# A change to a kernel

A Trainium2 kernel in Tile for eight cores. Each change is traced through the code before it is run; then its result is given, and at the end why.

## The inputs

From the reference program:

~~~python
D_MODEL = 1024
BATCH = 1
SEQ = 1024
DEPTH = 1
MIX_WIDTH = D_MODEL
SGU_GROUPS = 4
SGU_CH = D_MODEL // 8
SGU_WIDTH = SGU_GROUPS * SGU_CH
CHUNK = 128
DIFF_HEADS = 4
DIFF_QK_DIM = D_MODEL // 16
DIFF_V_DIM = 2 * DIFF_QK_DIM
DIFF_QK_WIDTH = DIFF_HEADS * 2 * DIFF_QK_DIM
DIFF_WIDTH = DIFF_HEADS * DIFF_V_DIM
Q_BLOCK = 128
IN_WIDTH = 2 * SGU_WIDTH + 2 * DIFF_QK_WIDTH + DIFF_WIDTH
MEM_LEN = 256
MEM_HEADS = 4
MEM_HEAD_DIM = D_MODEL // MEM_HEADS
MEM_WIDTH = MEM_HEADS * MEM_HEAD_DIM
N_GROUPS = 4
EXPERTS_PER_GROUP = 8
N_EXPERTS = N_GROUPS * EXPERTS_PER_GROUP
TOP_K = 2
D_EXPERT = D_MODEL // 2
EXPERT_BLOCK = 128
RMS_EPS = 1e-6
LN_EPS = 1e-5
kernel_name = "hymba_sgu_diffattn_alibi_memxattn_hmoe"
~~~

The reference program's inputs, by name, type and shape, before any split over the cores:

~~~text
x: bfloat16 [1, 1024, 1024]
mem: bfloat16 [1, 256, 1024]
norm_mix: bfloat16 [1, 1024]
w_in: bfloat16 [1, 1024, 2560]
sgu_ln_g: bfloat16 [1, 4, 128]
sgu_ln_b: bfloat16 [1, 4, 128]
sgu_w: bfloat16 [1, 4, 128, 128]
sgu_b: bfloat16 [1, 4, 128]
lambda_q1: bfloat16 [1, 64]
lambda_k1: bfloat16 [1, 64]
lambda_q2: bfloat16 [1, 64]
lambda_k2: bfloat16 [1, 64]
diff_subln: bfloat16 [1, 128]
w_out: bfloat16 [1, 1024, 1024]
norm_xq: bfloat16 [1, 1024]
norm_mem: bfloat16 [1, 1024]
w_q_mem: bfloat16 [1, 1024, 1024]
w_kv_mem: bfloat16 [1, 1024, 2048]
w_o_mem: bfloat16 [1, 1024, 1024]
norm_ffn: bfloat16 [1, 1024]
w_router_group: bfloat16 [1, 1024, 4]
b_router_group: bfloat16 [1, 4]
w_router_expert: bfloat16 [1, 1024, 32]
b_router_expert: bfloat16 [1, 32]
w_gate: bfloat16 [1, 32, 1024, 512]
w_up: bfloat16 [1, 32, 1024, 512]
w_down: bfloat16 [1, 32, 512, 1024]
norm_final: bfloat16 [1024]
~~~

## The kernel

This version passes the check below. Parts that the changes do not touch are left out, as marked.

~~~python
import numpy as np
import concourse.bass as bass
import concourse.tile as tile
from concourse import mybir
from contextlib import ExitStack
from concourse.replica_groups import get_cc_xor_peer_info
F32 = mybir.dt.float32
BF = mybir.dt.bfloat16
F16 = mybir.dt.float16
I32 = mybir.dt.int32
ACT = mybir.ActivationFunctionType
ALU = mybir.AluOpType
AX = mybir.AxisListType
ENG = mybir.EngineType
G8 = [list(range(8))]
C = 24
C0 = 16
C1 = C - C0
A2A = "R p S f -> S p R f"
def input_shard_spec():
    a = ("core_a", "core_b", "hbm")
    return {"x": (None, a, None)}
def kernel(tc, ins, outs):
    with tc.manual_schedule(engines={ENG.PE, ENG.Activation, ENG.DVE, ENG.Pool, ENG.SP}):
        body(tc, ins, outs)
def body(tc, ins, outs):
    nc = tc.nc
    with ExitStack() as es:
        cst = es.enter_context(tc.sbuf_pool(name="cst", bufs=1))
# ... lines 30 to 34 left out
        def k4(shape, dt, name):
            return pA.tile(shape, dt, tag="k4", bufs=3, name=name)
        def ps(shape=(128, 512), dt=F32):
            return psp.tile(list(shape), dt, tag="ps", bufs=8, name="pst")
        def small(shape, dt=F32, name="sm"):
            return act.tile(list(shape), dt, name=name)
        def load(dst, src, after=None, **kw):
            d = nc.sync.dma_start(out=dst, in_=src, **kw)
            if after is not None:
                tc.add_manual_dep(d.ins, after.ins.name,
                                  mybir.DependencyInfo(mybir.DependencyClass.Sync, mybir.DependencyReason.DATA), reason="pace")
            return d
        dummy = cst.tile([128, 1], F32, name="dummy")
        def mark():
            return nc.gpsimd.memset(dummy[:], 0.0)
        def bigw(name):
            return wts.tile([128, 8, 1024], BF, tag="bigw", bufs=4, name=name)
        def w8(name, shape):
            return wts.tile(shape, BF, tag="w8", bufs=3, name=name)
        x = pA.tile([128, 1024], BF, name="x")
        load(x[:], ins["x"][0])
        gmx = cst.tile([8, 128], BF, name="gmx")
# ... lines 57 to 59 left out
        gl = cst.tile([29, 128], BF, name="gl")
        sgw = wts.tile([128, 4, 128], BF, name="sgw")
        lng = pA.tile([128, 512], BF, name="lng")
        lnb = pA.tile([128, 512], BF, name="lnb")
        lamv = pA.tile([128, 4, 64], BF, name="lamv")
# ... lines 65 to 83 left out
        w_kv = wts.tile([128, 8, 256], BF, name="w_kv")
# ... lines 85 to 89 left out
        wz = cst.tile([128, 128], BF, name="wz")
        nc.vector.memset(wz[:], 0.0)
        junk = act.tile([128, 1024], BF, name="junk")
        nc.scalar.activation(junk[:, 0:1], wz[:, 0:1], ACT.Square)
        idf = cst.tile([128, 128], F32, name="idf")
        nc.gpsimd.memset(idf[:], 1.0)
        nc.gpsimd.affine_select(out=idf[:], in_=idf[:], compare_op=ALU.is_equal, fill=0.0, base=0,
                                pattern=[[-1, 128]], channel_multiplier=1)
        mhalf = cst.tile([128, 4], F32, name="mhalf")
        nc.gpsimd.memset(mhalf[:], -0.5)
        idb = cst.tile([128, 128], BF, name="idb")
        nc.vector.tensor_copy(idb[:], idf[:])
        onesb = cst.tile([128, 128], BF, name="onesb")
        nc.gpsimd.memset(onesb[:], 1.0)
        idh = cst.tile([128, 128], F16, name="idh")
        nc.vector.tensor_copy(idh[:], idf[:])
# ... lines 106 to 110 left out
        pc = cst.tile([128, 4], F32, name="pc")
# ... lines 112 to 114 left out
        tri = cst.tile([128, 128], BF, name="tri")
# ... lines 116 to 118 left out
        ioc_i = cst.tile([128, C], I32, name="ioc_i")
        nc.gpsimd.iota(ioc_i[:], pattern=[[1, C]], base=1, channel_multiplier=0)
        ioc = cst.tile([128, C], F32, name="ioc")
        nc.gpsimd.tensor_copy(ioc[:], ioc_i[:])
        def powm(out, in_, eps, more=None):
            n = out.free_size() if callable(out.free_size) else out.free_size
            if more is None:
                nc.gpsimd.tensor_scalar(out=out, in0=in_, scalar1=eps, scalar2=None, op0=ALU.add)
            else:
                nc.gpsimd.tensor_scalar(out=out, in0=in_, scalar1=more, scalar2=eps, op0=ALU.add, op1=ALU.add)
            nc.gpsimd.tensor_tensor(out=out, in0=out, in1=mhalf[:, 0:n], op=ALU.pow)
        def warm(n, w=128):
            p = ps()
            for _ in range(n):
                nc.tensor.matmul(p[:, :w], wz[:, 0:128], wz[:, :w], start=True, stop=True)
        def sq(src, n, ms):
            nc.scalar.activation(junk[:, :src.shape[-1]], src, ACT.Square, scale=float(n) ** -0.5, accum_out=ms)
        def mm(out, pairs, start=True, stop=True, chk=False):
            n = len(pairs)
            for i, (l, r) in enumerate(pairs):
                nc.tensor.matmul(out, l, r, start=(start and i == 0), stop=(stop and i == n - 1), skip_group_check=chk)
        def split(hi, lo, src):
            nc.scalar.copy(hi, src)
            nc.vector.tensor_tensor(out=lo, in0=src, in1=hi, op=ALU.subtract)
        def gsplit(hi, lo, src, g):
            nc.scalar.activation(hi, src, ACT.Copy, scale=g)
            nc.vector.scalar_tensor_tensor(out=lo, in0=src, scalar=g, in1=hi, op0=ALU.mult, op1=ALU.subtract)
        def banked(out, make, g, mid=None, dt=F32):
            pp = [ps((128, 512 if dt == F32 else 1024), dt) for _ in range(4)]
            sl = [pp[k % 4][:, 128 * (k // 4):128 * (k // 4) + 128] for k in range(8)]
            for q in range(2):
                for k in range(4 * q, 4 * q + 4):
                    make(k, sl[k])
                if q and mid:
                    mid()
                for k in range(4 * q, 4 * q + 4):
                    gsplit(out[0][:, k], out[1][:, k], sl[k], g[:, k:k + 1])
        def hilo(name):
            return (act.tile([128, 8, 128], BF, tag="hlh", bufs=2, name=name + "h"),
                    act.tile([128, 8, 128], BF, tag="hll", bufs=2, name=name + "l"))
        def diag_pool(r, name):
            dh = pA.tile([128, 128], BF, tag="dh", bufs=2, name=name + "h")
            dl = pA.tile([128, 128], BF, tag="dl", bufs=2, name=name + "l")
            df = pA.tile([128, 128], F32, tag="df", name=name + "f")
            nc.gpsimd.tensor_scalar(out=df[:], in0=idf[:], scalar1=r, scalar2=None, op0=ALU.mult)
            nc.gpsimd.tensor_copy(dh[:], df[:])
            nc.gpsimd.tensor_tensor(out=dl[:], in0=df[:], in1=dh[:], op=ALU.subtract)
            return dh[:], dl[:]
        def diag(r, name):
            dh = pA.tile([128, 128], BF, tag="dh", bufs=2, name=name + "h")
            dl = pA.tile([128, 128], BF, tag="dl", bufs=2, name=name + "l")
            nc.vector.tensor_scalar(out=dh[:], in0=idf[:], scalar1=r, scalar2=None, op0=ALU.mult)
            nc.vector.scalar_tensor_tensor(out=dl[:], in0=idf[:], scalar=r, in1=dh[:], op0=ALU.mult, op1=ALU.subtract)
            return dh[:], dl[:]
# ... lines 173 to 175 left out
        gTm = cst.tile([128, 8], F32, name="gTm")
# ... lines 177 to 180 left out
        def x_turn(q):
            for k in range(4 * q, 4 * q + 4):
                nc.tensor.transpose(xsl[k], x[:, 128 * k:128 * k + 128], idb[:])
            for k in range(4 * q, 4 * q + 4):
                gsplit(hT[0][:, k], hT[1][:, k], xsl[k], gTm[:, k:k + 1])
# ... lines 186 to 188 left out
        def qk_mm(k):
            for t in range(2):
                for b, (p, off) in enumerate(((pq, 0), (pk, 512))):
                    for h in range(4):
                        nc.tensor.matmul(p[:, 128 * h:128 * h + 128], w_qk[:, k, off + 128 * h:off + 128 * h + 128], hT[t][:, k],
                                         start=(k == 0 and t == 0 and h == 0), stop=(k == 7 and t == 1 and h == 3),
                                         skip_group_check=True)
# ... lines 196 to 204 left out
        Rx = cst.tile([128, 1, 128], F32, name="Rx")
        def spread(out, dgs):
            p = ps()
            for m, dg in enumerate(dgs):
                mm(p[:, 128 * m:128 * m + 128], [(onesb[:], d) for d in dg])
            nc.vector.tensor_copy(out, p[:, 0:128 * len(dgs)])
        bias = pA.tile([128, 1024], F32, name="bias")
# ... lines 212 to 221 left out
        gT = cst.tile([128, 29], F32, name="gT")
        nc.vector.tensor_copy(gT[:], pg[:, 0:29])
        g_mem, g_xq, g_ffn = gT[:, 0:8], gT[:, 8:16], gT[:, 16:24]
        sgbT = gT[:, 25:29]
        gsub = cst.tile([128, 1], F32, name="gsub")
        nc.vector.tensor_scalar(out=gsub[:], in0=gT[:, 24:25], scalar1=0.8, scalar2=None, op0=ALU.mult)
        qk = [pA.tile([64, 8, 128], BF, tag="qk", bufs=4, name="qk%d" % i) for i in range(4)]
# ... lines 229 to 237 left out
        Q = pA.tile([128, 8, 128], BF, name="Q")
        K = pA.tile([128, 8, 128], BF, name="K")
        KL = pA.tile([64, 8, 128], BF, name="KL")
        V = pA.tile([128, 8, 2, 128], BF, name="V")
        KK = pA.tile([128, 8, 2, 256], BF, name="KK")
        VV = pA.tile([128, 8, 2, 256], BF, name="VV")
        with tc.collective(replica_groups=G8, shared_outs=[Q[:], K[:], KL[:], V[:]], sems=2) as cc:
# ... lines 245 to 249 left out
            vd = pA.tile([128, 8, 2, 128], BF, tag="vo", name="vd")
# ... lines 251 to 271 left out
            mnh = pA.tile([128, 8, 256], BF, tag="mo", bufs=2, name="mnh")
            mnl = pA.tile([128, 8, 256], BF, tag="mo", bufs=2, name="mnl")
            gv = pA.tile([128, 4, 128], F32, name="gv")
            uu = pA.tile([128, 512], F32, name="uu")
            def gate(n):
                p = ps()
                mm(p[:], [(hT[i][:, k], w_uv[:, k, 512 - 512 * n:1024 - 512 * n]) for k in range(8) for i in range(2)])
                nc.scalar.activation((gv[:].rearrange("p g c -> p (g c)"), uu[:])[n], p[:], ACT.Gelu, scale=rx[:])
            osend = [None]
            st = {}
            def S(i):
                nk = (i + 1) * 128
                sb = k4([128, 1024], F32, "sb")
                mxs = small([128, 2], name="mxs%d" % i)
                nch = (nk + 511) // 512
                for c in range(nch):
                    w = min(512, nk - 512 * c)
                    kb = slice(4 * c, 4 * c + w // 128)
                    p = ps()
                    mm(p[:, :w], [(Q[:, i], K[:, kb]), (Q[0:64, i], KL[:, kb])])
                    nc.vector.tensor_tensor_reduce(out=sb[:, 512 * c:512 * c + w], in0=p[:, :w],
                                                   in1=bias[:, 1024 - nk + 512 * c:1024 - nk + 512 * c + w],
                                                   scale=1.0, scalar=-3e38, op0=ALU.add, op1=ALU.max, accum_out=mxs[:, c:c + 1])
                nmx = small([128, 1], name="nmx%d" % i)
                nc.vector.tensor_reduce(out=nmx[:], in_=mxs[:, :nch], axis=AX.X, op=ALU.max, negate=True)
                pr = pA.tile([128, 1024], F16, tag="pr", bufs=3, name="pr")
                sm = small([128, 1], name="smx%d" % i)
                nc.scalar.activation(pr[:, :nk], sb[:, :nk], ACT.Exp, bias=nmx[:], accum_out=sm[:])
                st[i] = [pr, sm]
            def T(i):
                pr, sm = st[i]
                nk = (i + 1) * 128
                pT = ps((128, 1024), F16)
                for b in range(i + 1):
                    nc.tensor.transpose(pT[:, 128 * b:128 * b + 128], pr[:, 128 * b:128 * b + 128], idh[:])
                pts = pA.tile([128, 1024], F16, tag="pts", bufs=2, name="pts")
                nc.vector.tensor_copy(pts[:, :nk], pT[:, :nk])
                co = small([128, 1], name="co%d" % i)
                nc.vector.reciprocal(co[:], sm[:])
                st[i] = [pts, co]
            def P(i):
                pts, co = st[i]
                if i == 7:
                    osend[0] = pA.tile([128, 8, 128], F32, name="osend")
                po = ps((128, 128))
                mm(po[:], [(pts[:, 128 * b:128 * b + 128], V[:, b, a]) for b in range(i + 1) for a in range(2)])
                nc.scalar.activation(osend[0][:, i], po[:], ACT.Copy, scale=co[:])
            rm = small([128, 2], name="rm")
            def mem_stats():
                for m in range(2):
                    sq(mem[:, m], 1024, rm[:, m:m + 1])
                powm(rm[:], rm[:], 1e-6)
            def mem_T():
                pp = [ps((128, 1024), BF) for _ in range(4)]
                sl = [pp[k % 4][:, 256 * (k // 4):256 * (k // 4) + 256] for k in range(8)]
                for k in range(8):
                    for m in range(2):
                        nc.tensor.transpose(sl[k][:, 128 * m:128 * m + 128], mem[:, m, 128 * k:128 * k + 128], idb[:])
                for k in range(8):
                    gsplit(mnh[:, k], mnl[:, k], sl[k], g_mem[:, k:k + 1])
            kvs = pA.tile([128, 4, 256], BF, name="kvs")
            def mem_k():
                p = ps()
                mm(p[:, :256], [(w_kv[:, k, 0:128], t[:, k]) for k in range(8) for t in (mnh, mnl)])
                Rm = k4([128, 256], F32, "Rm")
                spread(Rm[:], dgm)
                kf = k4([128, 256], F32, "kf")
                nc.vector.tensor_tensor(out=kf[:], in0=p[:, :256], in1=Rm[:], op=ALU.mult)
                split(kvs[:, 0], kvs[:, 1], kf[:])
            def mem_v():
                p = ps(), ps()
                for m in range(2):
                    sl = slice(128 * m, 128 * m + 128)
                    mm(p[m][:, 0:128], [(t[:, k, sl], w_kv[:, k, 128:256]) for k in range(8) for t in (mnh, mnl)])
                return p
            def mem_v_out(p):
                for m in range(2):
                    sl = slice(128 * m, 128 * m + 128)
                    gsplit(kvs[:, 2, sl], kvs[:, 3, sl], p[m][:, 0:128], rm[:, m:m + 1])
            wsT = pA.tile([128, 4, 128], BF, name="wsT")
            vnh = pA.tile([128, 512], BF, tag="qk", bufs=4, name="vnh")
            vnl = pA.tile([128, 512], BF, tag="qk", bufs=4, name="vnl")
            ao = uu
            vnf = gv[:].rearrange("p g c -> p (g c)")
            def sgu_w():
                pw = ps((128, 1024), BF)
                for g in range(4):
                    nc.tensor.transpose(pw[:, 128 * g:128 * g + 128], sgw[:, g], idb[:])
                nc.scalar.copy(wsT[:].rearrange("p g t -> p (g t)"), pw[:, :512])
                nc.gpsimd.affine_select(out=wsT[:], in_=wsT[:], compare_op=ALU.is_ge, fill=0.0, base=0,
                                        pattern=[[0, 4], [1, 128]], channel_multiplier=-1)
            mv = small([128, 4, 2], name="mv")
            lr = small([128, 4], name="lr")
            def sgu_stats():
                st6 = small([128, 4, 6], name="st6")
                for g in range(4):
                    nc.vector.bn_stats(out=st6[:, g], in_=gv[:, g])
                    nc.vector.bn_aggr(out=mv[:, g], in_=st6[:, g])
                nc.gpsimd.tensor_copy(lr[:], mv[:, :, 1])
                powm(lr[:], lr[:], 1e-5)
            def sgu_ln():
                for g in range(4):
                    nc.vector.tensor_scalar(out=gv[:, g], in0=gv[:, g], scalar1=mv[:, g, 0:1], scalar2=lr[:, g:g + 1],
                                            op0=ALU.subtract, op1=ALU.mult)
                nc.gpsimd.tensor_tensor(out=vnf, in0=vnf, in1=lng[:], op=ALU.mult)
                nc.gpsimd.tensor_tensor(out=vnf, in0=vnf, in1=lnb[:], op=ALU.add)
            def sgu_mm():
                p = ps()
                for g in range(4):
                    sl = slice(128 * g, 128 * g + 128)
                    mm(p[:, sl], [(wsT[:, g], vnh[:, sl]), (wsT[:, g], vnl[:, sl])])
                for g in range(4):
                    sl = slice(128 * g, 128 * g + 128)
                    nc.vector.scalar_tensor_tensor(out=ao[:, sl], in0=p[:, sl], scalar=sgbT[:, g:g + 1], in1=uu[:, sl],
                                                   op0=ALU.add, op1=ALU.mult)
            cT = hilo("cT")
            def a_T():
                p = ps()
                for j in range(4):
                    nc.tensor.transpose(p[:, 128 * j:128 * j + 128], ao[:, 128 * j:128 * j + 128], idf[:])
                split(cT[0][:, 0:4], cT[1][:, 0:4], p[:].rearrange("p (j t) -> p j t", j=4))
            mem_stats()
# ... lines 394 to 401 left out
            sgu_ln()
            S(5)
            T(7)
            split(vnh[:], vnl[:], vnf)
            T(6)
        S(4)
        P(7)
        sgu_mm()
        T(5)
        S(3)
        P(6)
        T(4)
# ... lines 414 to 435 left out
        orecv = pA.tile([128, 8, 128], F32, tag="vo", name="orecv")
        oo = k4([128, 4, 128], F32, "oo")
        oms = small([128, 4], name="oms")
        def oo_head():
            for h in range(2):
                nc.vector.scalar_tensor_tensor(out=oo[:, 2 * h:2 * h + 2], in0=orecv[:, 4 * h + 1:4 * h + 4:2], scalar=lam[:],
                                               in1=orecv[:, 4 * h:4 * h + 4:2], op0=ALU.mult, op1=ALU.add)
            for g in range(4):
                if g % 2:
                    nc.vector.tensor_tensor_reduce(out=junk[:, 512 + 128 * g:640 + 128 * g], in0=oo[:, g], in1=oo[:, g], scale=1.0 / 128, scalar=0.0,
                                                   op0=ALU.mult, op1=ALU.add, accum_out=oms[:, g:g + 1])
                else:
                    sq(oo[:, g], 128, oms[:, g:g + 1])
            powm(oms[:], oms[:], 1e-6)
        with tc.collective(replica_groups=G8, shared_outs=[orecv[:], KK[:], VV[:]], sems=3) as cc:
            cc.remote_dma_broadcast_einops(orecv[:], osend[0][:], remote_sem=cc.sems[0], rearrange=A2A)
            cc.wait_inc(cc.sems[0], 16, acquire=[orecv[:]])
            a_T()
            mem_k()
            cc.remote_dma_broadcast_einops(KK[:].rearrange("p r a d -> p r (a d)"), kvs[:, 0:2].rearrange("p a d -> p (a d)"),
                                           remote_sem=cc.sems[1], repeat="R p f -> S p R f")
            cc.wait_inc(cc.sems[1], 16, acquire=[KK[:]])
            pv = mem_v()
            px = [ps((128, 256)) for _ in range(4)]
            def px_half(n):
                mm(px[n][:], [(cT[i][:, k], w_out[:, k, 256 * n:256 * n + 256]) for k in range(4) for i in range(2)], stop=False)
# ... lines 462 to 465 left out
            cc.remote_dma_broadcast_einops(VV[:].rearrange("p r a d -> p r (a d)"), kvs[:, 2:4].rearrange("p a d -> p (a d)"),
                                           remote_sem=cc.sems[2], repeat="R p f -> S p R f")
            cc.wait_inc(cc.sems[2], 16, acquire=[VV[:]])
            m_o = mark()
        brt = cst.tile([128, 36], BF, name="brt")
        load(brt[:, 0:4], ins["b_router_group"][0].partition_broadcast(128), after=m_o)
        load(brt[:, 4:36], ins["b_router_expert"][0].partition_broadcast(128))
        w_r = wts.tile([128, 8, 36], BF, name="w_r")
# ... lines 474 to 478 left out
        WE = {}
        def load_expert(e, parts="gud"):
            if "g" in parts:
                WE[e] = [bigw("wgu"), None]
            if "d" in parts:
                WE[e][1] = w8("wd", [128, 4, 1024])
            for c, d in (("g", wg_d), ("u", wu_d), ("d", wd_d)):
                if c in parts:
                    t = {"g": WE[e][0][:, :, 0:512], "u": WE[e][0][:, :, 512:1024], "d": WE[e][1] and WE[e][1][:]}[c]
                    load(t, d[bass.ds(pid_sp + 8 * e, 1)].rearrange("o p k f -> p (o k) f"))
# ... lines 489 to 501 left out
        def residual(px, lhs, w, ks, res, name, gcols, tT, early):
            o = act.tile([128, 1024], F32, tag="big", bufs=2, name=name)
            ms4 = small([128, 4], name="ms_" + name)
            r = small([128, 1], name="r_" + name)
            pp = [ps((128, 256)) for _ in range(4)]
            qs = [slice(256 * n, 256 * n + 256) for n in range(4)]
            def turn(n):
                for k in range(2):
                    nc.tensor.transpose(pp[n][:, 128 * k:128 * k + 128], o[:, 256 * n + 128 * k:256 * n + 128 * k + 128], idf[:])
            def cut(n):
                ks2 = [(2 * n + k, pp[n][:, 128 * k:128 * k + 128], gcols[:, 2 * n + k:2 * n + k + 1]) for k in range(2)]
                for k, src, g in ks2:
                    nc.scalar.activation(tT[0][:, k], src, ACT.Copy, scale=g)
                for k, src, g in ks2:
                    nc.vector.scalar_tensor_tensor(out=tT[1][:, k], in0=src, scalar=g, in1=tT[0][:, k], op0=ALU.mult, op1=ALU.subtract)
            for n in range(4):
                mm(px[n][:], [(lhs[i][:, k], w[:, k, qs[n]]) for k in ks for i in range(2)], start=False)
                nc.vector.tensor_tensor(out=o[:, qs[n]], in0=px[n][:], in1=res[:, qs[n]], op=ALU.add)
                if n:
                    turn(n - 1)
                    cut(n - 1)
                sq(o[:, qs[n]], 1024, ms4[:, n:n + 1])
            early()
            turn(3)
            cut(3)
            nc.gpsimd.tensor_scalar(out=r[:], in0=ms4[:, 0:1], scalar1=ms4[:, 1:2], scalar2=ms4[:, 2:3], op0=ALU.add, op1=ALU.add)
            powm(r[:], r[:], 1e-6, ms4[:, 3:4])
            return o, r
# ... lines 530 to 532 left out
        def qsplit(p, jj):
            sl = slice(jj, jj + 2)
            split(qT[0][:, sl], qT[1][:, sl], p.rearrange("p (j t) -> p j t", j=2))
        def mA0(ks):
            if not pA0:
                pA0.extend((ps((128, 256)), ps((128, 256))))
            for k in ks:
                for t in range(2):
                    for j in range(4):
                        nc.tensor.matmul(pA0[j // 2][:, 128 * (j % 2):128 * (j % 2) + 128], w_q[:, k, 128 * j:128 * j + 128], xT[t][:, k],
                                         start=(k == 0 and t == 0 and j % 2 == 0), stop=(k == 7 and t == 1 and j % 2 == 1),
                                         skip_group_check=True)
# ... lines 545 to 548 left out
        oT = (pA.tile([128, 8, 128], BF, tag="qk", bufs=4, name="oTh"), pA.tile([128, 8, 128], BF, tag="qk", bufs=4, name="oTl"))
        mp = pA.tile([128, 4, 256], F16, tag="qk", bufs=4, name="mp")
        mpT = pA.tile([128, 8, 128], F16, tag="qk", bufs=4, name="mpT")
        px2 = []
        def mA1(jj):
            p = ps((128, 256))
            for j in range(2):
                mm(p[:, 128 * j:128 * j + 128],
                   [(w_q[:, k, 128 * (jj + j):128 * (jj + j) + 128], xT[t][:, k]) for k in range(8) for t in range(2)])
            qsplit(p[:], jj)
        def mB(hd):
            p = ps((128, 256))
            prs = []
            for R in (2 * hd, 2 * hd + 1):
                prs += [(qT[0][:, R], KK[:, R, 0]), (qT[0][:, R], KK[:, R, 1]), (qT[1][:, R], KK[:, R, 0])]
            mm(p[:], prs)
            nm = small([128, 1], name="nm%d" % hd)
            nc.vector.tensor_reduce(out=nm[:], in_=p[:], axis=AX.X, op=ALU.max, negate=True)
            nc.vector.tensor_tensor(out=nm[:], in0=nm[:], in1=rs[:], op=ALU.mult)
            msum = small([128, 1], name="msum%d" % hd)
            pe_ = k4([128, 256], F32, "pe_")
            nc.scalar.activation(pe_[:], p[:], ACT.Exp, bias=nm[:], scale=rs[:], accum_out=msum[:])
            nc.vector.reciprocal(msum[:], msum[:])
            nc.vector.tensor_scalar(out=mp[:, hd], in0=pe_[:], scalar1=msum[:], scalar2=None, op0=ALU.mult)
        def mC(hd):
            pT = ps((128, 1024), F16)
            for b in range(2):
                nc.tensor.transpose(pT[:, 128 * b:128 * b + 128], mp[:, hd, 128 * b:128 * b + 128], idh[:])
            nc.vector.tensor_copy(mpT[:, 2 * hd:2 * hd + 2].rearrange("p b t -> p (b t)"), pT[:, 0:256])
        def mD(hd):
            p = ps((128, 256))
            for j in range(2):
                R = 2 * hd + j
                mm(p[:, 128 * j:128 * j + 128],
                   [(VV[:, R, a, 128 * m:128 * m + 128], mpT[:, 2 * hd + m]) for m in range(2) for a in range(2)])
            sl = slice(2 * hd, 2 * hd + 2)
            split(oT[0][:, sl], oT[1][:, sl], p[:].rearrange("p (j t) -> p j t", j=2))
        def mE(hd, quarters=range(4)):
            for n in quarters:
                sl = slice(256 * n, 256 * n + 256)
                mm(px2[n][:], [(oT[i][:, k], w_o[:, k, sl]) for k in (2 * hd, 2 * hd + 1) for i in range(2)],
                   start=(hd == 0), stop=False)
        mA0(range(2, 8))
        for a in range(2):
            qsplit(pA0[a][:], 2 * a)
        mA1(4)
        mB(0)
        mB(1)
        load_expert(2)
        mA1(6)
        mC(0)
        mB(2)
        mC(1)
        mD(0)
        mD(1)
        mB(3)
        px2 += [ps((128, 256)) for _ in range(4)]
        mE(0)
        mC(2)
        mC(3)
        mE(1, (0, 1))
        mD(2)
        mD(3)
        mE(1, (2, 3))
        tT = hilo("tT")
        esA.close()
        pC = es.enter_context(tc.sbuf_pool(name="pC", bufs=1, reuse_waits="tile"))
        tb = pC.tile([128, 1024], BF, name="tb")
        prt, ptb = [], []
        def route(ks):
            if not prt:
                prt.append(ps((128, 36)))
                ptb.extend((ps(), ps()))
            for k in ks:
                for i in range(2):
                    nc.tensor.matmul(prt[0][:], tT[i][:, k], w_r[:, k], start=(k == 0 and i == 0), stop=(k == 7 and i == 1))
                mm(ptb[k // 4][:, 128 * (k % 4):128 * (k % 4) + 128], [(tT[i][:, k], idb[:]) for i in range(2)])
        x2, r2 = residual(px2, oT, w_o, (4, 5, 6, 7), x1, "x2", g_ffn, tT, lambda: route(range(4)))
        route(range(4, 8))
        p = prt[0]
        lg = small([128, 36], name="lg")
        nc.vector.scalar_tensor_tensor(out=lg[:], in0=p[:], scalar=r2[:], in1=brt[:], op0=ALU.mult, op1=ALU.add)
        for n in range(2):
            nc.scalar.activation(tb[:, 512 * n:512 * n + 512], ptb[n][:], ACT.Copy, scale=r2[:])
# ... lines 633 to 642 left out
        ab = pC.tile([128, 32], BF, name="ab")
# ... lines 644 to 660 left out
        D0 = pC.tile([128, 4, 8, C0], BF, name="D0")
        D1 = pC.tile([128, 4, 8, C1], BF, name="D1")
        def onehot(D, e, m, lo, n):
            Df = D[:].rearrange("p e s c -> p (e s) c")
            nc.vector.tensor_tensor(out=Df[:, 8 * e:8 * e + 8 * m], in0=slot[:, 8 * e:8 * e + 8 * m].unsqueeze(2).broadcast_to([128, 8 * m, n]),
                                    in1=ioc[:, lo:lo + n].unsqueeze(1).broadcast_to([128, 8 * m, n]), op=ALU.is_equal)
        gfin = pC.tile([128, 1024], BF, name="gfin")
        xs0 = pC.tile([128, 4, 8, 8, C0], BF, name="xs0")
        xr0 = pC.tile([128, 4, 8, 8, C0], BF, name="xr0")
        xs1 = pC.tile([128, 8, 4, 8, C1], BF, name="xs1")
        xr1 = pC.tile([128, 8, 4, 8, C1], BF, name="xr1")
        cnt = small([1, 8, 4], name="cnt")
        cntr = small([1, 8, 4], name="cntr")
        ys1 = pC.tile([8 * C1, 4, 1024], BF, name="ys1")
        with tc.collective(replica_groups=G8, shared_outs=[xr0[:], xr1[:], cntr[:]], sems=6) as cc:
            onehot(D0, 0, 1, 0, C0)
            onehot(D0, 1, 3, 0, C0)
            for e in range(4):
# ... lines 679 to 692 left out
                cc.remote_dma_broadcast_einops(xr0[:, e].rearrange("p r k c -> p r (k c)"), xs0[:, e].rearrange("p r k c -> p r (k c)"),
                                               remote_sem=cc.sems[e], rearrange=A2A)
                cc.wait_inc(cc.sems[e], 16, acquire=[xr0[:, e]])
            cc.remote_dma_broadcast_einops(cntr[:], cnt[:], remote_sem=cc.sems[4], rearrange=A2A)
            cc.wait_inc(cc.sems[4], 16, acquire=[cntr[:]])
            HC, YS = {}, {}
            def GU(e):
                wgu, wd = WE[e]
                hc = pC.tile([128, 4, 8 * C0], BF, tag="hc", bufs=2, name="hc")
                pgt, put = ps(), ps()
                for p, o in ((pgt, 0), (put, 512)):
                    for m in range(4):
                        f = o + 128 * m
                        mm(p[:, 128 * m:128 * m + 128], [(wgu[:, k, f:f + 128], xr0[:, e, :, k]) for k in range(8)])
                sg = pC.tile([128, 512], F32, tag="sg", bufs=2, name="sg")
                nc.scalar.activation(sg[:], pgt[:], ACT.Silu)
                nc.vector.tensor_tensor(out=hc[:].rearrange("p m c -> p (m c)"), in0=put[:], in1=sg[:], op=ALU.mult)
                HC[e] = hc
# ... lines 711 to 718 left out
            cc.remote_dma_broadcast_einops(xr1[:].rearrange("p r e k c -> p r (e k c)"), xs1[:].rearrange("p r e k c -> p r (e k c)"),
                                           remote_sem=cc.sems[5], rearrange=A2A)
            cc.wait_inc(cc.sems[5], 16, acquire=[xr1[:]])
            m_x = mark()
        GU(0)
# ... lines 724 to 726 left out
        flg = small([1, 8], I32, name="flg")
# ... lines 728 to 731 left out
        WHY = "only compared"
# ... lines 733 to 742 left out
        W = small([128, 32], name="W")
# ... lines 744 to 746 left out
        dwc = pC.tile([128, 4, 8, C0], BF, name="dwc")
        dwd = pC.tile([128, 4, 8, C1], BF, name="dwd")
# ... lines 749 to 751 left out
        cm0 = pC.tile([8 * C0, 4, 128], BF, name="cm0")
        cm1 = pC.tile([16 * C1, 2, 128], BF, name="cm1")
        def combine_mats():
            p0 = ps((128, 1024), BF)
            for e in range(4):
                nc.tensor.transpose(p0[:, 128 * e:128 * e + 128], dwc[:, e].rearrange("p r c -> p (r c)"), idb[:])
            for e in range(2):
                nc.tensor.transpose(p0[:, 512 + 128 * e:640 + 128 * e], dwd[:, 2 * e:2 * e + 2].rearrange("p e r c -> p (e r c)"), idb[:])
            nc.vector.tensor_copy(cm0[:].rearrange("p e t -> p (e t)"), p0[:, :512])
            nc.vector.tensor_copy(cm1[:].rearrange("p e t -> p (e t)"), p0[:, 512:768])
        y0r = pC.tile([8 * C0, 4, 1024], BF, name="y0r")
        y1r = pC.tile([16 * C1, 2, 1024], BF, name="y1r")
        pc_ = []
        def DN(e, cc):
            wgu, wd = WE[e]
            ys0 = pC.tile([128, 1024], BF, tag="ys0", bufs=2, name="ys0")
            for n in range(2):
                sl = slice(512 * n, 512 * n + 512)
                p = ps()
                mm(p[:], [(HC[e][:, m], wd[:, m, sl]) for m in range(4)])
                if n:
                    nc.vector.tensor_copy(ys0[:, sl], p[:])
                else:
                    nc.scalar.copy(ys0[:, sl], p[:])
            cc.remote_dma_broadcast_einops(y0r[:, e], ys0[:], remote_sem=cc.sems[e], rearrange="R (S c) f -> S (R c) f")
        T1 = {}
        def tier1_gu(e):
            n1 = 8 * C1
            wgu, wd = WE[e]
            filled = nc.values_load(flg[:, e:e + 1], engines=(ENG.PE, ENG.Activation, ENG.DVE), min_val=0, max_val=128,
                                    skip_runtime_bounds_check_because=WHY)
            hc = pC.tile([128, 4, n1], BF, tag="hc1", name="hc1")
            with tc.If(filled > C0):
                pgt, put = ps(), ps()
                for p, o in ((pgt, 0), (put, 512)):
                    for m in range(4):
                        f = o + 128 * m
                        mm(p[:, n1 * m:n1 * m + n1], [(wgu[:, k, f:f + 128], xr1[:, :, e, k]) for k in range(8)])
                sg = pC.tile([128, 4 * n1], F32, tag="sg1", name="sg1")
                nc.scalar.activation(sg[:], pgt[:, 0:4 * n1], ACT.Silu)
                nc.vector.tensor_tensor(out=hc[:].rearrange("p m c -> p (m c)"), in0=put[:, 0:4 * n1], in1=sg[:], op=ALU.mult)
            T1[e] = filled, hc
        def tier1_down(e, cc):
            n1 = 8 * C1
            wgu, wd = WE[e]
            filled, hc = T1[e]
            with tc.If(filled > C0):
                for n in range(2):
                    sl = slice(512 * n, 512 * n + 512)
                    p = ps()
                    mm(p[0:n1], [(hc[:, m], wd[:, m, sl]) for m in range(4)])
                    if n:
                        nc.vector.tensor_copy(ys1[:, e, sl], p[0:n1])
                    else:
                        nc.scalar.copy(ys1[:, e, sl], p[0:n1])
            y1 = y1r[n1 * (e % 2):n1 * (e % 2) + n1, e // 2]
            cc.remote_dma_broadcast_einops(y1, ys1[:, e], remote_sem=cc.sems[e], rearrange="R (S c) f -> S (R c) f")
            cc.wait_inc(cc.sems[e], 32, acquire=[y0r[:, e], y1])
        def SPILL():
            wgu, wd = WE[3]
            most = nc.values_load(flg[:, 4:5], min_val=0, max_val=128, skip_runtime_bounds_check_because=WHY)
            with tc.If(most > C):
                tbT = pC.tile([128, 8, 128], BF, tag="tbT", name="tbT")
                p = ps((128, 1024), BF)
                for k in range(8):
                    nc.tensor.transpose(p[:, 128 * k:128 * k + 128], tb[:, 128 * k:128 * k + 128], idb[:])
                nc.vector.tensor_copy(tbT[:].rearrange("p k t -> p (k t)"), p[:])
                wov = small([128, 32], name="wov")
                nc.vector.tensor_scalar(out=wov[:], in0=slot[:], scalar1=float(C), scalar2=None, op0=ALU.is_gt)
                nc.vector.tensor_tensor(out=wov[:], in0=wov[:], in1=W[:], op=ALU.mult)
                with tc.For_i(0, 32) as ex:
                    for t, d in ((wgu[:, :, 0:512], wg_d), (wgu[:, :, 512:1024], wu_d), (wd[:], wd_d)):
                        nc.sync.dma_start(out=t, in_=d[bass.ds(ex, 1)].rearrange("o p k f -> p (o k) f"))
                    wcol = pC.tile([128, 1], F32, tag="wcol", name="wcol")
                    nc.vector.tensor_copy(wcol[:], wov[:, bass.ds(ex, 1)])
                    hc = pC.tile([128, 4, 128], BF, tag="hcs", name="hcs")
                    pgt, put = ps(), ps()
                    for p, o in ((pgt, 0), (put, 512)):
                        for m in range(4):
                            f = o + 128 * m
                            mm(p[:, 128 * m:128 * m + 128], [(wgu[:, k, f:f + 128], tbT[:, k]) for k in range(8)])
                    sg = pC.tile([128, 512], F32, tag="sgs", name="sgs")
                    nc.scalar.activation(sg[:], pgt[:], ACT.Silu)
                    nc.vector.tensor_tensor(out=hc[:].rearrange("p m c -> p (m c)"), in0=put[:], in1=sg[:], op=ALU.mult)
                    for n in range(2):
                        sl = slice(512 * n, 512 * n + 512)
                        p = ps()
                        mm(p[:], [(hc[:, m], wd[:, m, sl]) for m in range(4)])
                        nc.vector.scalar_tensor_tensor(out=x2[:, sl], in0=p[:], scalar=wcol[:], in1=x2[:, sl], op0=ALU.mult, op1=ALU.add)
        def CB(e, n):
            sl = slice(512 * n, 512 * n + 512)
            mm(pc_[n][:], [(cm0[:, e], y0r[:, e, sl])], start=(e == 0), stop=False)
        def CB1(h, n):
            sl = slice(512 * n, 512 * n + 512)
            mm(pc_[n][:], [(cm1[:, h], y1r[:, h, sl])], start=False, stop=(h == 1))
        with tc.collective(replica_groups=G8, shared_outs=[y0r[:], y1r[:]], sems=4) as cc:
            for e in range(4):
                if e < 3:
                    GU(e + 1)
                tier1_gu(e)
                DN(e, cc)
                tier1_down(e, cc)
                if e == 0:
                    load_expert(3, "d")
                if e == 1:
                    combine_mats()
                    fa = bigw("fa")
                    nc.gpsimd.memset(fa[:, 1:8], 0.0)
            SPILL()
            pc_ += [ps(), ps()]
            for e in range(3):
                for n in range(2):
# ... lines 864 to 866 left out
        x3 = act.tile([128, 1024], F32, tag="big", bufs=2, name="x3")
        ms3 = small([128, 3], name="ms3")
        r3 = small([128, 1], name="r3")
        fo = pC.tile([128, 1024], BF, name="fo")
        o = outs[0][0].rearrange("(r p) f -> p r f", p=128)
        NP = 4
        PW = 1024 // NP
        with tc.collective(replica_groups=G8, shared_outs=[fa[:]], sems=NP) as cc:
# ... lines 875 to 881 left out
            for n in (2, 3):
                nc.vector.tensor_tensor(out=x3[:, qs[n]], in0=pc_[1][:, 256 * n - 512:256 * n - 256], in1=x2[:, qs[n]], op=ALU.add)
            sq(x3[:, qs[2]], 1024, ms3[:, 1:2])
            nc.vector.tensor_tensor_reduce(out=junk[:, qs[3]], in0=x3[:, qs[3]], in1=x3[:, qs[3]], scale=1.0 / 1024, scalar=0.0,
                                           op0=ALU.mult, op1=ALU.add, accum_out=ms3[:, 2:3])
            nc.gpsimd.tensor_scalar(out=r3[:], in0=ms3[:, 0:1], scalar1=ms3[:, 1:2], scalar2=1e-6, op0=ALU.add, op1=ALU.add)
            powm(r3[:], r3[:], 0.0, ms3[:, 2:3])
            for n in (2, 3):
                nc.vector.tensor_tensor(out=x3[:, qs[n]], in0=x3[:, qs[n]], in1=gfin[:, qs[n]], op=ALU.mult)
            for n in (0, 1):
                nc.vector.scalar_tensor_tensor(out=fo[:, qs[n]], in0=x3[:, qs[n]], scalar=r3[:], in1=gfin[:, qs[n]], op0=ALU.mult, op1=ALU.mult)
            for n in (2, 3):
                nc.scalar.activation(fo[:, qs[n]], x3[:, qs[n]], ACT.Copy, scale=r3[:])
            for arm in tc.SwitchCoreId([ENG.Pool], n=256):
                rank = arm.logical % 8
                if rank:
                    to = get_cc_xor_peer_info(arm.logical, rank, node_id_4=arm.node_id_4)
                    for j in range(NP):
                        sl = slice(PW * j, PW * j + PW)
                        cc.remote_dma(fa[:, rank, sl], fo[:, sl], remote_sem=cc.sems[j], pid=to.peer_pid,
                                      routing_id=to.peer_routing_id, dma_engine_mask=to.peer_dma_mask)
                else:
                    cc.wait_entry_barrier(synchronizes=[fo[:]])
                    total = sum(bin(get_cc_xor_peer_info(arm.logical + r, r, node_id_4=arm.node_id_4).peer_dma_mask).count("1")
                                for r in range(1, 8))
                    for j in range(NP):
                        cc.wait_inc(cc.sems[j], total, acquire=[fa[:, 1:8, PW * j:PW * j + PW]])
        nc.sync.dma_start(out=o[:, 0], in_=fo[:])
        for j in range(NP):
            sl = slice(PW * j, PW * j + PW)
            nc.sync.dma_start(out=o[:, 1:8, sl], in_=fa[:, 1:8, sl])
~~~

## The check

Each version is built for the chip and then run in the instruction-level simulator with its race detector on. The run must end, and the outputs must be finite and agree with the reference within bounds. A version can fail by a data race, a semaphore race, a deadlock, NaN or inf, wrong values, a read of memory that it has not written, or a refusal by the build. The simulator fills memory that was never written with NaN and refuses most reads of bytes that still belong to an earlier tile. Tile gives a tile its slot at its first write; tiles of one tag take their slots in the order in which the code first writes them, while other ready work may be reordered; a deadlock over slots is found when the kernel is built. The race detector takes semaphore waits and drains, with what follows from them, as order. Queue order serves between TensorE's matmuls and transposes, except in the row-tile case below; on another engine it does not order a compute instruction's write after an earlier compute instruction's read, whatever the distance. It also counts as data races, when nothing orders them, two engines on one PSUM bank and 32-partition quadrant, reads included; two matmuls from different row tiles of one tiling mode into one bank and quadrant; and two Pool instructions in which different Q7 cores both read or both write the same 16 partitions, the cores being counted from each operand's start partition. A wait on an engine's compute instruction covers its earlier compute instructions. Most reads of SBUF or PSUM bytes last written under another tensor's name are refused, padding included.

## Change 1, to the kernel above

~~~diff
--- before.py
+++ after.py
@@ -95,8 +95,6 @@
         nc.gpsimd.memset(idf[:], 1.0)
         nc.gpsimd.affine_select(out=idf[:], in_=idf[:], compare_op=ALU.is_equal, fill=0.0, base=0,
                                 pattern=[[-1, 128]], channel_multiplier=1)
-        mhalf = cst.tile([128, 4], F32, name="mhalf")
-        nc.gpsimd.memset(mhalf[:], -0.5)
         idb = cst.tile([128, 128], BF, name="idb")
         nc.vector.tensor_copy(idb[:], idf[:])
         onesb = cst.tile([128, 128], BF, name="onesb")
@@ -121,12 +119,10 @@
         ioc = cst.tile([128, C], F32, name="ioc")
         nc.gpsimd.tensor_copy(ioc[:], ioc_i[:])
         def powm(out, in_, eps, more=None):
-            n = out.free_size() if callable(out.free_size) else out.free_size
-            if more is None:
-                nc.gpsimd.tensor_scalar(out=out, in0=in_, scalar1=eps, scalar2=None, op0=ALU.add)
-            else:
-                nc.gpsimd.tensor_scalar(out=out, in0=in_, scalar1=more, scalar2=eps, op0=ALU.add, op1=ALU.add)
-            nc.gpsimd.tensor_tensor(out=out, in0=out, in1=mhalf[:, 0:n], op=ALU.pow)
+            if more is not None:
+                nc.gpsimd.tensor_scalar(out=out, in0=in_, scalar1=more, scalar2=None, op0=ALU.add)
+                in_ = out
+            nc.gpsimd.tensor_scalar(out=out, in0=in_, scalar1=eps, scalar2=-0.5, op0=ALU.add, op1=ALU.pow)
         def warm(n, w=128):
             p = ps()
             for _ in range(n):
@@ -382,8 +378,8 @@
                     mm(p[:, sl], [(wsT[:, g], vnh[:, sl]), (wsT[:, g], vnl[:, sl])])
                 for g in range(4):
                     sl = slice(128 * g, 128 * g + 128)
-                    nc.vector.scalar_tensor_tensor(out=ao[:, sl], in0=p[:, sl], scalar=sgbT[:, g:g + 1], in1=uu[:, sl],
-                                                   op0=ALU.add, op1=ALU.mult)
+                    nc.scalar.activation(vnf[:, sl], p[:, sl], ACT.Identity, bias=sgbT[:, g:g + 1])
+                nc.gpsimd.tensor_tensor(out=ao[:], in0=vnf, in1=ao[:], op=ALU.mult)
             cT = hilo("cT")
             def a_T():
                 p = ps()
@@ -402,12 +398,12 @@
             sgu_ln()
             S(5)
             T(7)
+            T(6)
             split(vnh[:], vnl[:], vnf)
-            T(6)
         S(4)
         P(7)
+        T(5)
         sgu_mm()
-        T(5)
         S(3)
         P(6)
         T(4)
@@ -515,10 +511,12 @@
                 for k, src, g in ks2:
                     nc.vector.scalar_tensor_tensor(out=tT[1][:, k], in0=src, scalar=g, in1=tT[0][:, k], op0=ALU.mult, op1=ALU.subtract)
             for n in range(4):
-                mm(px[n][:], [(lhs[i][:, k], w[:, k, qs[n]]) for k in ks for i in range(2)], start=False)
+                mm(px[n][:], [(lhs[i][:, k], w[:, k, qs[n]]) for k in ks[:2] for i in range(2)], start=False, stop=False)
+                if n:
+                    turn(n - 1)
+                mm(px[n][:], [(lhs[i][:, k], w[:, k, qs[n]]) for k in ks[2:] for i in range(2)], start=False)
                 nc.vector.tensor_tensor(out=o[:, qs[n]], in0=px[n][:], in1=res[:, qs[n]], op=ALU.add)
                 if n:
-                    turn(n - 1)
                     cut(n - 1)
                 sq(o[:, qs[n]], 1024, ms4[:, n:n + 1])
             early()
@@ -556,6 +554,7 @@
                 mm(p[:, 128 * j:128 * j + 128],
                    [(w_q[:, k, 128 * (jj + j):128 * (jj + j) + 128], xT[t][:, k]) for k in range(8) for t in range(2)])
             qsplit(p[:], jj)
+        MB, MD = {}, {}
         def mB(hd):
             p = ps((128, 256))
             prs = []
@@ -568,6 +567,9 @@
             msum = small([128, 1], name="msum%d" % hd)
             pe_ = k4([128, 256], F32, "pe_")
             nc.scalar.activation(pe_[:], p[:], ACT.Exp, bias=nm[:], scale=rs[:], accum_out=msum[:])
+            MB[hd] = msum, pe_
+        def mBn(hd):
+            msum, pe_ = MB[hd]
             nc.vector.reciprocal(msum[:], msum[:])
             nc.vector.tensor_scalar(out=mp[:, hd], in0=pe_[:], scalar1=msum[:], scalar2=None, op0=ALU.mult)
         def mC(hd):
@@ -581,6 +583,9 @@
                 R = 2 * hd + j
                 mm(p[:, 128 * j:128 * j + 128],
                    [(VV[:, R, a, 128 * m:128 * m + 128], mpT[:, 2 * hd + m]) for m in range(2) for a in range(2)])
+            MD[hd] = p
+        def mDs(hd):
+            p = MD[hd]
             sl = slice(2 * hd, 2 * hd + 2)
             split(oT[0][:, sl], oT[1][:, sl], p[:].rearrange("p (j t) -> p j t", j=2))
         def mE(hd, quarters=range(4)):
@@ -594,21 +599,29 @@
         mA1(4)
         mB(0)
         mB(1)
+        mBn(0)
+        mBn(1)
         load_expert(2)
         mA1(6)
         mC(0)
+        mC(1)
         mB(2)
-        mC(1)
         mD(0)
+        mDs(0)
+        mB(3)
         mD(1)
-        mB(3)
+        mBn(2)
+        mDs(1)
+        mBn(3)
         px2 += [ps((128, 256)) for _ in range(4)]
         mE(0)
         mC(2)
         mC(3)
         mE(1, (0, 1))
         mD(2)
+        mDs(2)
         mD(3)
+        mDs(3)
         mE(1, (2, 3))
         tT = hilo("tT")
         esA.close()
@@ -622,6 +635,7 @@
             for k in ks:
                 for i in range(2):
                     nc.tensor.matmul(prt[0][:], tT[i][:, k], w_r[:, k], start=(k == 0 and i == 0), stop=(k == 7 and i == 1))
+            for k in ks:
                 mm(ptb[k // 4][:, 128 * (k % 4):128 * (k % 4) + 128], [(tT[i][:, k], idb[:]) for i in range(2)])
         x2, r2 = residual(px2, oT, w_o, (4, 5, 6, 7), x1, "x2", g_ffn, tT, lambda: route(range(4)))
         route(range(4, 8))
@@ -762,54 +776,41 @@
         y0r = pC.tile([8 * C0, 4, 1024], BF, name="y0r")
         y1r = pC.tile([16 * C1, 2, 1024], BF, name="y1r")
         pc_ = []
-        def DN(e, cc):
+        def flag(i, engines=None):
+            kw = {} if engines is None else dict(engines=engines)
+            return nc.values_load(flg[:, i:i + 1], min_val=0, max_val=128, skip_runtime_bounds_check_because=WHY, **kw)
+        PAD = (ENG.PE, ENG.Activation, ENG.DVE)
+        def DN(e, cc, filled):
+            n1 = 8 * C1
             wgu, wd = WE[e]
             ys0 = pC.tile([128, 1024], BF, tag="ys0", bufs=2, name="ys0")
-            for n in range(2):
-                sl = slice(512 * n, 512 * n + 512)
-                p = ps()
-                mm(p[:], [(HC[e][:, m], wd[:, m, sl]) for m in range(4)])
-                if n:
-                    nc.vector.tensor_copy(ys0[:, sl], p[:])
-                else:
-                    nc.scalar.copy(ys0[:, sl], p[:])
-            cc.remote_dma_broadcast_einops(y0r[:, e], ys0[:], remote_sem=cc.sems[e], rearrange="R (S c) f -> S (R c) f")
-        T1 = {}
-        def tier1_gu(e):
-            n1 = 8 * C1
-            wgu, wd = WE[e]
-            filled = nc.values_load(flg[:, e:e + 1], engines=(ENG.PE, ENG.Activation, ENG.DVE), min_val=0, max_val=128,
-                                    skip_runtime_bounds_check_because=WHY)
-            hc = pC.tile([128, 4, n1], BF, tag="hc1", name="hc1")
-            with tc.If(filled > C0):
+            def down(hc, out, rows):
+                p = ps(), ps()
+                for n in range(2):
+                    mm(p[n][0:rows], [(hc[:, m], wd[:, m, 512 * n:512 * n + 512]) for m in range(4)])
+                nc.scalar.copy(out[:, 0:512], p[0][0:rows])
+                nc.vector.tensor_copy(out[:, 512:768], p[1][0:rows, 0:256])
+                nc.scalar.copy(out[:, 768:1024], p[1][0:rows, 256:512])
+            with tc.If(filled > C0) as spread_out:
                 pgt, put = ps(), ps()
                 for p, o in ((pgt, 0), (put, 512)):
                     for m in range(4):
                         f = o + 128 * m
                         mm(p[:, n1 * m:n1 * m + n1], [(wgu[:, k, f:f + 128], xr1[:, :, e, k]) for k in range(8)])
                 sg = pC.tile([128, 4 * n1], F32, tag="sg1", name="sg1")
+                hc1 = pC.tile([128, 4, n1], BF, tag="hc1", name="hc1")
                 nc.scalar.activation(sg[:], pgt[:, 0:4 * n1], ACT.Silu)
-                nc.vector.tensor_tensor(out=hc[:].rearrange("p m c -> p (m c)"), in0=put[:, 0:4 * n1], in1=sg[:], op=ALU.mult)
-            T1[e] = filled, hc
-        def tier1_down(e, cc):
-            n1 = 8 * C1
-            wgu, wd = WE[e]
-            filled, hc = T1[e]
-            with tc.If(filled > C0):
-                for n in range(2):
-                    sl = slice(512 * n, 512 * n + 512)
-                    p = ps()
-                    mm(p[0:n1], [(hc[:, m], wd[:, m, sl]) for m in range(4)])
-                    if n:
-                        nc.vector.tensor_copy(ys1[:, e, sl], p[0:n1])
-                    else:
-                        nc.scalar.copy(ys1[:, e, sl], p[0:n1])
+                nc.vector.tensor_tensor(out=hc1[:].rearrange("p m c -> p (m c)"), in0=put[:, 0:4 * n1], in1=sg[:], op=ALU.mult)
+                down(HC[e], ys0[:], 128)
+                down(hc1, ys1[:, e], n1)
+            with spread_out.Else():
+                down(HC[e], ys0[:], 128)
             y1 = y1r[n1 * (e % 2):n1 * (e % 2) + n1, e // 2]
+            cc.remote_dma_broadcast_einops(y0r[:, e], ys0[:], remote_sem=cc.sems[e], rearrange="R (S c) f -> S (R c) f")
             cc.remote_dma_broadcast_einops(y1, ys1[:, e], remote_sem=cc.sems[e], rearrange="R (S c) f -> S (R c) f")
             cc.wait_inc(cc.sems[e], 32, acquire=[y0r[:, e], y1])
-        def SPILL():
+        def SPILL(most):
             wgu, wd = WE[3]
-            most = nc.values_load(flg[:, 4:5], min_val=0, max_val=128, skip_runtime_bounds_check_because=WHY)
             with tc.If(most > C):
                 tbT = pC.tile([128, 8, 128], BF, tag="tbT", name="tbT")
                 p = ps((128, 1024), BF)
@@ -848,16 +849,19 @@
             for e in range(4):
                 if e < 3:
                     GU(e + 1)
-                tier1_gu(e)
-                DN(e, cc)
-                tier1_down(e, cc)
+                    fl = flag(e, PAD)
+                else:
+                    most = flag(4)
+                DN(e, cc, fl)
                 if e == 0:
                     load_expert(3, "d")
                 if e == 1:
                     combine_mats()
                     fa = bigw("fa")
                     nc.gpsimd.memset(fa[:, 1:8], 0.0)
-            SPILL()
+                if e == 2:
+                    fl = flag(3, PAD)
+            SPILL(most)
             pc_ += [ps(), ps()]
             for e in range(3):
                 for n in range(2):
@@ -885,7 +889,7 @@
             nc.vector.tensor_tensor_reduce(out=junk[:, qs[3]], in0=x3[:, qs[3]], in1=x3[:, qs[3]], scale=1.0 / 1024, scalar=0.0,
                                            op0=ALU.mult, op1=ALU.add, accum_out=ms3[:, 2:3])
             nc.gpsimd.tensor_scalar(out=r3[:], in0=ms3[:, 0:1], scalar1=ms3[:, 1:2], scalar2=1e-6, op0=ALU.add, op1=ALU.add)
-            powm(r3[:], r3[:], 0.0, ms3[:, 2:3])
+            nc.gpsimd.tensor_scalar(out=r3[:], in0=r3[:], scalar1=ms3[:, 2:3], scalar2=-0.5, op0=ALU.add, op1=ALU.pow)
             for n in (2, 3):
                 nc.vector.tensor_tensor(out=x3[:, qs[n]], in0=x3[:, qs[n]], in1=gfin[:, qs[n]], op=ALU.mult)
             for n in (0, 1):
@@ -896,7 +900,7 @@
                 rank = arm.logical % 8
                 if rank:
                     to = get_cc_xor_peer_info(arm.logical, rank, node_id_4=arm.node_id_4)
-                    for j in range(NP):
+                    for j in (0, 2, 1, 3):
                         sl = slice(PW * j, PW * j + PW)
                         cc.remote_dma(fa[:, rank, sl], fo[:, sl], remote_sem=cc.sems[j], pid=to.peer_pid,
                                       routing_id=to.peer_routing_id, dma_engine_mask=to.peer_dma_mask)
@@ -907,6 +911,6 @@
                     for j in range(NP):
                         cc.wait_inc(cc.sems[j], total, acquire=[fa[:, 1:8, PW * j:PW * j + PW]])
         nc.sync.dma_start(out=o[:, 0], in_=fo[:])
-        for j in range(NP):
+        for j in (0, 2, 1, 3):
             sl = slice(PW * j, PW * j + PW)
             nc.sync.dma_start(out=o[:, 1:8, sl], in_=fa[:, 1:8, sl])
~~~

### Trace

1. Hunks in order.
 - powm: `mhalf` goes; Pool `tensor_scalar` does add then pow with -0.5.
 - sgu_mm: four ACT Identity writes into `vnf` (the tile `gv`), then one Pool multiply into `ao` (the tile `uu`).
 - T(6) moves before the vnh split, T(5) before sgu_mm: tags pts, pr, ps, qk.
 - residual: px[n] accumulates in two halves with `turn(n - 1)` between; banks px and pp.
 - mB is split into mB and mBn, mD into mD and mDs: tags k4, qk, ps.
 - route: router matmuls first, then the ptb ones.
 - DN merges both tiers under If/Else: ys0, ys1, hc1, sg1, ps, `cc.sems[e]`; flag loads move.
 - Tail: r3 uses a fused pow; pieces go in the order 0, 2, 1, 3.

2. powm. Without `more`, (in + eps)^-0.5 is one instruction; with it, `out = in_ + more`, then `in_ = out`, then eps and pow. The values are unchanged. Pool pow was already in use through `tensor_tensor`, and a pointer scalar1 with an immediate scalar2 was already in the old `more` form. All operands are SBUF tiles starting at partition 0, so a Q7 core touches only its own 16 partitions in the chained pair. Any other use of `mhalf` would be in left-out lines; none is printed.

3. r3. It holds ms0 + ms1 + 1e-6, and the new line adds ms2 and raises to -0.5. The old call added 0.0 too, so the value is the same.

4. sgu_mm. The old result is (p + sgb)·uu. Now `nc.scalar.activation(vnf[:, sl], p[:, sl], ACT.Identity, bias=sgbT[:, g:g + 1])` gives p + sgb in fp32, and Pool multiplies it by `ao`. Pool operands are `vnf` and `ao`, both SBUF; PSUM is read by ACT only, which suits the rule in the Trainium skill's PSUM page that GpSimd cannot touch PSUM. Does overwriting vnf destroy a value still needed? Its last reader is `split(vnh[:], vnl[:], vnf)` on ACT and DVE, which precedes sgu_mm in the code; the write-after-read on tile gv is recorded and gets a semaphore. sgu_mm's own matmuls also need vnl, the DVE output. a_T then reads ao after the Pool write, a tracked dependency.

5. T and P order. pr has 3 slots: S(7), S(6), S(5) fill them if they open the sequence; S(4) needs pr7, freed by T(7), and S(3) needs pr6, freed by T(6), both earlier in code. pts has 2: T(7), T(6), then T(5) needs pts7, last read in P(7), which still stands before T(5). T(4) needs pts6, read in P(6), also before it. Moving T(5) ahead of sgu_mm does not reverse a release. On DVE the vnh split now stands after the T(6) copy, which needs only PE transposes of pr6; ACT wrote pr6 earlier. No cycle arises.

6. residual. For n = 0 there are two halves with no turn. For n = 1: k 4, 5 with stop False, `turn(0)` into pp[0], then k 6, 7. turn(0) needs o[:, 0:256], written by the DVE add at n = 0. Could the transpose's start clear the open px[1] group? pp[0] and px[1] are separate ps tiles, each padded to a bank, and the zero region is one bank. Slots for x2: px2 take four, then mC(2), mC(3), mD(2), mD(3) make eight; pp[0] is the ninth and can reuse px2[0], read by the add at n = 0, before turn(0). pp[1] and pp[2] follow the same way, at n = 2 and 3. prt comes after all four adds. ks is sliceable as `(4, 5, 6, 7)`; the x1 call is left out.

7. mB and mBn. k4 has 3 slots: pe_0, pe_1, pe_2, then pe_3 needs pe_0, freed by mBn(0), which stands before mB(2). mC(0) and mC(1) follow mBn(0) and mBn(1); mC(2) and mC(3) follow mBn(2) and mBn(3). mDs(0) precedes mE(0), mDs(1) precedes mE(1), and mDs(3) precedes residual, which reads oT 4 to 7. qk first-write order remains mp, mpT, oT. mB(3) reads qT 6, 7 from mA1(6), earlier. Each MB and MD entry is set before its use.

8. route. prt starts at k = 0, i = 0 and stops at k = 7, i = 1; ptb is in other banks. The first call reads tT 0 to 3, cut at 0 and 1. The reorder changes no sum.

9. DN, flags. e = 0, 1, 2 load flag(e) after GU(e + 1); after DN(2) `fl = flag(3, PAD)`; at e = 3 `most = flag(4)`, then DN(3, fl). Indices match. `most` stays live across one If in a register; SPILL uses the passed value. The writes of flg are left out, but nothing printed places them later.

10. DN, values. Both branches write all 1024 columns of ys0: 0:512, 512:768, 768:1024, from p[0] and the two halves of p[1]. hc1 is [128, 4, 64] and p[n][0:64] matches ys1[:, e] with 64 rows. When Else runs, ys1[:, e] is sent without a write, as it was when the old If was false; the line that fills it is left out.

11. DN, bank question: DVE reads p[1] columns 0:256 and ACT columns 256:512, one bank, all quadrants. The Trainium skill's PSUM page counts reads against reads as a collision. They belong to one tile p[1], and Tile serialises two engines on the same bank within a tensor, so a semaphore separates them. gsplit likewise has ACT and DVE read one slice.

12. DN, slots. ys0 has 2 slots; ys0 of e = 2 takes that of e = 0, still possibly being sent. Is the Else write covered as well as the If write? Both are accesses of one tile whose slot requires the earlier tile's release, and the semaphores for these accesses are Tile's task; the printed lines show no manual override of them. The wait's placement in each branch is not visible. Old code already wrote hc first inside an If and read it later, but not in two branches. hc(e + 1) takes hc(e - 1), last read in DN(e - 1). `load_expert(3, "d")` needs wd0, read in DN(0) before it.

13. Semaphores. Each `cc.sems[e]` gets two broadcasts of 16, and one wait for 32 follows both. Only the full count is waited on, so merging the sends creates no ambiguous value. Pool is outside the If and reads ys0 through a tracked dependency.

14. Tail. Sends and output DMAs run 0, 2, 1, 3; each j has its own semaphore and its own column piece, and each of the four waits remains. Order alone changes.

15. Weighing. No certain fault was found. The riskiest new access is the ys0 write in the Else branch, closed by Tile's slot release for a tile with accessors in both branches; next is the shared p[1] bank, closed by serialisation within one tensor. If it failed, a data race there would be likeliest. The forecast is a pass.

Verdict before the run: it passes the check (chance of passing: 72 in 100).

### Result

The version was refused by the build.

~~~text
AssertionError: tensor_scalar on nc.gpsimd: op0=add and op1=pow must each be one of bypass, add, subtract, mult, max, min, is_equal, is_gt, is_ge, is_le, is_lt, the Pool engine's TENSOR_SCALAR op set (neuron-cc: NCC_IXCG966 "Instruction engine check failed (Pool)"; a bit-vector op pair is a Vector-engine-only form there, NCC_IBIR766). not_equal and the bit-vector ops run on nc.vector.tensor_scalar; divide, pow, mod and abs_max on neither engine's tensor_scalar
~~~

## Why change 1 failed

Another version passed the same check. Against the failing version:

~~~diff
--- before.py
+++ after.py
@@ -95,6 +95,8 @@
         nc.gpsimd.memset(idf[:], 1.0)
         nc.gpsimd.affine_select(out=idf[:], in_=idf[:], compare_op=ALU.is_equal, fill=0.0, base=0,
                                 pattern=[[-1, 128]], channel_multiplier=1)
+        mhalf = cst.tile([128, 4], F32, name="mhalf")
+        nc.gpsimd.memset(mhalf[:], -0.5)
         idb = cst.tile([128, 128], BF, name="idb")
         nc.vector.tensor_copy(idb[:], idf[:])
         onesb = cst.tile([128, 128], BF, name="onesb")
@@ -119,10 +121,12 @@
         ioc = cst.tile([128, C], F32, name="ioc")
         nc.gpsimd.tensor_copy(ioc[:], ioc_i[:])
         def powm(out, in_, eps, more=None):
-            if more is not None:
-                nc.gpsimd.tensor_scalar(out=out, in0=in_, scalar1=more, scalar2=None, op0=ALU.add)
-                in_ = out
-            nc.gpsimd.tensor_scalar(out=out, in0=in_, scalar1=eps, scalar2=-0.5, op0=ALU.add, op1=ALU.pow)
+            n = out.free_size() if callable(out.free_size) else out.free_size
+            if more is None:
+                nc.gpsimd.tensor_scalar(out=out, in0=in_, scalar1=eps, scalar2=None, op0=ALU.add)
+            else:
+                nc.gpsimd.tensor_scalar(out=out, in0=in_, scalar1=more, scalar2=eps, op0=ALU.add, op1=ALU.add)
+            nc.gpsimd.tensor_tensor(out=out, in0=out, in1=mhalf[:, 0:n], op=ALU.pow)
         def warm(n, w=128):
             p = ps()
             for _ in range(n):
@@ -889,7 +893,7 @@
             nc.vector.tensor_tensor_reduce(out=junk[:, qs[3]], in0=x3[:, qs[3]], in1=x3[:, qs[3]], scale=1.0 / 1024, scalar=0.0,
                                            op0=ALU.mult, op1=ALU.add, accum_out=ms3[:, 2:3])
             nc.gpsimd.tensor_scalar(out=r3[:], in0=ms3[:, 0:1], scalar1=ms3[:, 1:2], scalar2=1e-6, op0=ALU.add, op1=ALU.add)
-            nc.gpsimd.tensor_scalar(out=r3[:], in0=r3[:], scalar1=ms3[:, 2:3], scalar2=-0.5, op0=ALU.add, op1=ALU.pow)
+            powm(r3[:], r3[:], 0.0, ms3[:, 2:3])
             for n in (2, 3):
                 nc.vector.tensor_tensor(out=x3[:, qs[n]], in0=x3[:, qs[n]], in1=gfin[:, qs[n]], op=ALU.mult)
             for n in (0, 1):
~~~

The build stopped at an operator check. The message objects to a `tensor_scalar` on `nc.gpsimd` with `op0=add` and `op1=pow`: each must come from a printed list (bypass, add, subtract, mult, max, min and five comparisons), and pow is not on it. The rule comes from the message, which adds that pow runs on neither engine's `tensor_scalar`.

Two lines of the change have that pair. One is in `powm`: `scalar1=eps, scalar2=-0.5, op0=ALU.add, op1=ALU.pow`. The other computes r3 at the tail: `scalar1=ms3[:, 2:3], scalar2=-0.5, op0=ALU.add, op1=ALU.pow`. The message names no line. The first one met is likely the call of `powm` that comes earliest in the code, and the r3 line would be refused by the same list (not run separately).

The repair brings back `mhalf`, filled with -0.5. `powm` then adds with `tensor_scalar`, using only `ALU.add`, and raises to the power with `tensor_tensor(out=out, in0=out, in1=mhalf[:, 0:n], op=ALU.pow)`, a different instruction that the passing kernel already used. The r3 line becomes `powm(r3[:], r3[:], 0.0, ms3[:, 2:3])`. This cures the fault: no `tensor_scalar` in the repaired hunks carries pow, and the value computed is the same.

On a chip. The build refuses this version, so no program exists and nothing reaches a chip.

The trace in hindsight. Step 2 went wrong. It said "Pool pow was already in use through `tensor_tensor`" and took that as cover for pow in `tensor_scalar`, assuming that one instruction's operators are another's. It checked the arithmetic, the partitions and the pairing of a pointer with an immediate scalar, but not the operator itself. Step 3 compared only the value of r3 and passed the same pair.

The printed code held a warning. The starting kernel paid for a constant tile, a memset and a separate `tensor_tensor` to raise to -0.5, while `tensor_scalar` in the same function already took two operators in its `more` form. Every Pool `tensor_scalar` printed there uses only add or mult. That does not prove a ban, but it made pow the operator to doubt.

Step 15 ranked the `ys0` write in the Else branch and the shared `p[1]` bank highest; the version that passed keeps both unchanged. The failure was a refusal by the build, not the data race which that step held likeliest.

To carry over. When a change folds an operator from one Pool instruction into another, check that operator against the target instruction's own list, since pow in `tensor_tensor` does not license pow in `tensor_scalar`. A constant tile kept only to feed such an operator is a reason to look.
